# A change to a kernel

A Trainium2 kernel in raw Bass. Each change is traced through the code before it is run; then its result is given, and at the end why.

## The inputs

From the reference program:

~~~python
D_MODEL = 1024
BATCH = 1
SEQ = 256
DEPTH = 2
CHUNK = 64
N_A = DEPTH // 2
N_B = DEPTH - N_A
RET_HEADS = 4
RET_DK = D_MODEL // RET_HEADS
RET_DV = 2 * RET_DK
RET_V = RET_HEADS * RET_DV
MLA_HEADS = 8
QK_NOPE = 128
QK_ROPE = 64
V_HEAD = 128
Q_LORA = 256
KV_LORA = 128
Q_BLOCK = 128
N_EXPERTS = 16
N_GROUPS = 4
EXPERTS_PER_GROUP = N_EXPERTS // N_GROUPS
TOP_K = 2
D_EXPERT = 512
ROPE_THETA = 10000.0
EPS = 1e-6
kernel_name = "yoco_retention_mla_grouped_moe"
_drawn_inputs = setup_inputs
def setup_inputs(seed: int = 0) -> dict:
    key = jax.random.key(seed)
    ks = jax.random.split(key, 32)
    f32 = jnp.float32
    D = D_MODEL
    def nrm(k, shape, fan_in, mult=1.0):
        return jax.random.normal(k, shape, f32) * (mult * fan_in ** -0.5)
    def gain(k, shape):
        return 1.0 + 0.02 * jax.random.normal(k, shape, f32)
    offset = jax.random.randint(ks[2], (BATCH, 1), 0, 4096, dtype=jnp.int32)
    positions = offset + jnp.arange(SEQ, dtype=jnp.int32)[None, :]
    return {
        "x": jax.random.normal(ks[0], (BATCH, SEQ, D), f32),
        "c": jax.random.normal(ks[1], (BATCH, D), f32),
        "positions": positions,
        "w_mod": nrm(ks[3], (DEPTH, D, 6 * D), D, 0.5),
        "b_mod": 0.02 * jax.random.normal(ks[4], (DEPTH, 6 * D), f32),
        "norm_mix": gain(ks[5], (DEPTH, D)),
        "norm_ffn": gain(ks[6], (DEPTH, D)),
        "ret_w_in": nrm(ks[7], (N_A, D, 2 * D + 2 * RET_V), D),
        "ret_w_out": nrm(ks[8], (N_A, RET_V, D), RET_V),
        "w_mod_kv": nrm(ks[9], (D, 2 * D), D, 0.5),
        "b_mod_kv": 0.02 * jax.random.normal(ks[10], (2 * D,), f32),
        "norm_kv": gain(ks[11], (D,)),
        "mla_w_kv_a": nrm(ks[12], (D, KV_LORA + QK_ROPE), D),
        "mla_kv_norm": gain(ks[13], (KV_LORA,)),
        "mla_w_kv_b": nrm(ks[14], (KV_LORA, MLA_HEADS * (QK_NOPE + V_HEAD)), KV_LORA),
        "mla_w_q_a": nrm(ks[15], (N_B, D, Q_LORA), D),
        "mla_q_norm": gain(ks[16], (N_B, Q_LORA)),
        "mla_w_q_b": nrm(ks[17], (N_B, Q_LORA, MLA_HEADS * (QK_NOPE + QK_ROPE)), Q_LORA),
        "mla_w_o": nrm(ks[18], (N_B, MLA_HEADS * V_HEAD, D), MLA_HEADS * V_HEAD),
        "router_w": nrm(ks[19], (D, N_EXPERTS), D),
        "router_b": 0.01 * jax.random.normal(ks[20], (N_EXPERTS,), f32),
        "moe_w_gate": nrm(ks[21], (DEPTH, N_EXPERTS, D, D_EXPERT), D),
        "moe_w_up": nrm(ks[22], (DEPTH, N_EXPERTS, D, D_EXPERT), D),
        "moe_w_down": nrm(ks[23], (DEPTH, N_EXPERTS, D_EXPERT, D), D_EXPERT),
        "final_norm": gain(ks[24], (D,)),
    }
def setup_inputs(seed=0):
    import zlib
    import numpy as np
    out = dict(_drawn_inputs(seed))
    spreads = {}
    factors = {'b_mod_kv': 4.69,
     'norm_kv': 8.0,
     'mla_kv_norm': 8.0,
     'mla_q_norm': 8.0,
     'final_norm': 2.86}
    for name, (base, spread) in spreads.items():
        noise = np.random.default_rng([zlib.crc32(name.encode()), seed]).standard_normal(out[name].shape)
        drawn = base * np.exp(spread * noise) if base else spread * noise
        out[name] = __import__('jax').numpy.asarray(drawn.astype(out[name].dtype))
    for name, factor in factors.items():
        out[name] = (out[name] * factor).astype(out[name].dtype)
    return out
~~~

## The kernel

This version passes the check below. Parts that the changes do not touch are left out, as marked.

~~~python
from contextlib import ExitStack
import numpy as np
import concourse.bass as bass
from concourse import mybir
F32 = mybir.dt.float32
I32 = mybir.dt.int32
ALU = mybir.AluOpType
ACT = mybir.ActivationFunctionType
AX = mybir.AxisListType
P = 128
D = 1024
KT = D // P
# ... lines 13 to 34 left out
C_FREQ = C_ROW + 2 * P - 1
C_OVER = C_FREQ + 2
C_TOKEN = C_OVER + ROUNDS - 1
C_BACK = C_TOKEN + TT
C_DECAY = C_BACK + 2 * TT
NO_ROW = 1024
C_ALL = C_DECAY + RH * SEQ
def constants():
    c = np.zeros((P, C_ALL), np.float32)
    i = np.arange(P)
    c[:, C_IDENT:C_IDENT + P] = np.eye(P)
    c[:, C_TRI:C_TRI + P] = i[:, None] < i[None, :]
    c[:, C_ONES:C_ONES + P] = 1
    c[:, C_SLOT:C_SLOT + SLOTS] = np.arange(SLOTS) + 1
    c[:, C_OVER:C_OVER + ROUNDS - 1] = SLOTS * np.arange(1, ROUNDS) + 0.5
    c[:, C_TOKEN:C_TOKEN + TT] = 2 * (i[:, None] + P * np.arange(TT)) - NO_ROW
    c[:, C_BACK:C_BACK + 2 * TT] = (2 * (i[:, None, None] + P * np.arange(TT)[:, None]) + np.arange(2)).reshape(P, -1) - NO_ROW
    for e in range(NE):
        c[e::32, C_SUM4 + e] = 1
    c[:, C_ROW + P - 1] = 1
    j = np.arange(EG)
    c[:, C_EARLIER:C_EARLIER + EG * EG] = np.where(j[None, :] < j[:, None], -np.finfo(np.float32).tiny, 0).reshape(-1)
    c[:, C_FREQ] = 10000.0 ** (-i / P)
    c[:, C_FREQ + 1] = np.tile(10000.0 ** (-i[:HALF] / HALF), P // HALF)
    n = np.arange(SEQ)
    for h in range(RH):
        g = np.log1p(-(2.0 ** (-5.0 - h)))
# ... lines 62 to 73 stand in the diff
for _v, _w in enumerate(MODV):
    for _half in range(2 if _w in GATES or 2 * _v < FIRST_MOD else 1):
        FOLDED[(_v, _half)] = len(FOLDED) + 1
MOD_STORED = {}
for _v, _w in enumerate(MODV):
    for _half in range(2 if _w in GATES or 2 * _v < FIRST_MOD else 0):
        MOD_STORED[(_v, _half)] = len(MOD_STORED) + 1
FOLDED_ALL = [max(n for (w, _), n in FOLDED.items() if w == v) for v in range(len(MODV))]
N_ROWS, N_LATE = 15, 5
WIN = [0, 2, 1, 3] + [b for h in range(RH) for b in (4 + h, 8 + h)]
EARLY = 3
STREAM = [("mod", 0), ("mod", 1), ("win", 0), ("win", 1), ("win", 2), ("mod", 2), ("mod", 3)]
MODS_PER_ROUND = (0, 0, 0, 1, 2, 2, 2, 2, 2, 2, 2, 1)
ROUND_MODS = []
_m = FIRST_MOD
for _r in range(12):
    ROUND_MODS.append(list(range(_m, _m + MODS_PER_ROUND[_r])))
    _m += len(ROUND_MODS[-1])
    if _r >= EARLY:
        STREAM.append(("win", _r))
    if _r > EARLY:
        STREAM += [("mod", m) for m in ROUND_MODS[-1]]
    elif _r == EARLY:
        STREAM += [("mod", m) for m in range(FIRST_MOD, _m)]
assert _m == LATE_MOD
STREAM += [("wout", i) for i in range(4)]
N_RET = len(STREAM)
# ... lines 101 to 105 left out
MLA_ITEMS = [("kva", 0), ("qa", 0), ("kvb", 0), ("qb", 0)] + [("mod", m) for m in range(LATE_MOD, LATE_MOD + 6)]
MLA_ITEMS += [("wo0", 0), ("wo1", 0)] + [("mod", m) for m in range(LATE_MOD + 6, N_MOD)]
# ... lines 108 to 123 left out
def build_kernel(nc, t, out):
    with ExitStack() as ctx:
# ... lines 126 to 154 left out
        turned = sb("turned", [P, len(ROW_PAIRS), 2, KT])
# ... lines 156 to 243 left out
        bank = [ctx.enter_context(nc.psum_tensor(f"bank{i}", [P, 512], F32)) for i in range(8)]
# ... lines 245 to 276 left out
        mod_step, mod_sum, mod_folded, mod_stored = (
            sem(n) for n in ("mod_step", "mod_sum", "mod_folded", "mod_stored"))
# ... lines 279 to 319 left out
        def _(sp):
            def source(kind, n):
                if kind == "mod":
                    m, b = MODV[n // 2]
# ... lines 324 to 343 left out
            def load(i, src, halves=(0, 1)):
                if len(src.shape) == 4:
                    dst = slot(i).rearrange("p (a k n) -> p a k n", a=2, k=2)
                    for f in halves:
                        sp.dma_start(dst[:, f], src[:, f]).then_inc(landed[f][i % RING], 16)
# ... lines 349 to 351 left out
                for f in halves:
# ... lines 353 to 355 left out
                    sp.dma_start(dst[:, ks, ns], src[:, ks, ns]).then_inc(landed[f][i % RING], 16)
# ... lines 357 to 362 left out
            def released(i):
                kind, n = STREAM[i] if i < N_RET else MLA_ITEMS[i - MLA_AT]
                s, v = {"mod": (mod_sum, n + 1), "win": (win_done, 2 * n + 2), "wout": (wo_used, n + 1),
# ... lines 366 to 369 left out
                sp.wait_ge(s, v)
            sp.dma_start(rows[0:1, :], t["c"]).then_inc(small_in, 16)
            sp.dma_start(rows[1:13, :], t["b_mod"].rearrange("l (r c) -> (l r) c", c=D)).then_inc(small_in, 16)
            for tt in range(TT):
                sp.dma_start(h[:, tt, :], t["x"][0, tok(tt), :]).then_inc(x_in[tt], 16)
# ... lines 375 to 386 left out
            for i in range(AT[("win", EARLY)], N_RET):
                kind, n = STREAM[i]
                released(i - RING)
                load(i, source(kind, n))
            for l in range(2):
                base = MOE_AT[l]
                def fill(m, f):
                    w = matrix(l, m // 6, m % 6)
                    w = w[:, 4 * f:4 * f + 4, :] if m % 6 < 4 else w[:, f]
                    b = HOMES[l][m][0]
                    sp.dma_start(home(l, m, f), w).then_inc(landed[f][b] if b < RING else outside_in[f][b - RING], 16)
                def outside_down():
                    if l == 0:
                        sp.wait_ge(o_done, 2 * RH)
                    else:
                        sp.wait_ge(att_o, MH)
                    fill(4, 0)
                    fill(4, 1)
                    fill(5, 0)
                if l:
                    outside_down()
                for j in range(4):
                    released(base - RING + j)
                    fill(j, 0)
                    fill(j, 1)
                if l == 0:
# ... lines 413 to 420 stand in the diff
                    fill(6 + j, 1)
                sp.wait_ge(h_ready, 4 * l + 4)
                fill(5, 1)
# ... lines 424 to 429 stand in the diff
                        sp.wait_ge((S["gate_half"], S["gate_done"])[f], begun)
                    elif q % 6 < 4:
                        sp.wait_ge(S["up_done"], begun * 2)
                    else:
                        sp.wait_ge(S["down_done"], begun * 2)
                ended = []
                def begun_behind(pair):
                    if len(ended) == pair:
                        ended.append(sp.value_load(bounds[l][0:1, pair + 1:pair + 2], min_val=pair + 1, max_val=ROUNDS * PAIRS * (l + 1)))
                    return ended[pair]
                n = len(BUFFERS[l])
                for m in range(n, 6 * PAIRS, 2):
                    begun = begun_behind((m - n) // 6)
                    for f in range(2):
                        used(m - n, f, begun)
                        fill(m, f)
                        fill(m + 1, f)
                if l == 0:
                    for j, (kind, n) in enumerate(MLA_ITEMS):
                        if j < RING:
                            slot_of = (MLA_AT + j) % RING
                            q = max(m for m in range(6 * PAIRS) if HOMES[0][m][0] == slot_of)
                            used(q, 1, begun_behind(q // 6))
                        else:
                            released(MLA_AT + j - RING)
                        load(MLA_AT + j, source(kind, n))
            for tt in range(TT):
                sp.wait_ge(h_ready, 8 + tt + 1)
                sp.dma_start(out[0, tok(tt), :], acc[:, tt, :]).then_inc(stored, 16)
            sp.wait_ge(stored, 16 * TT)
        @block.tensor
        def _(pe):
# ... lines 462 to 465 left out
            def keep_warm(n, b):
                for _ in range(n):
                    pe.matmul(bank[b][:], ones, cst[:, 0:512], start=True, stop=True)
# ... lines 469 to 494 left out
                w = slot(i).rearrange("p (k n) -> p k n", k=KT)
                arrived(i)
                for k in range(KT):
                    g = 32 * (k % 4)
                    ins = pe.matmul(bank[4 + m][g:g + 32, :], cpad[:, k, :], w[:, k, :], start=(k < 4), stop=(k >= 4))
                ins.then_inc(mod_parts, 1)
            def mod_fold(m):
                pe.wait_ge(mod_sum, m + 1)
                v, f = divmod(m, 2)
                for j in range(4):
                    o = bank[(6, 6, 4, 5)[m]][:, 4 * f + j:4 * f + j + 1]
                    ins = pe.matmul(o, part[:, v, f * 512 + j * P:f * 512 + (j + 1) * P], ones[:, 0:1], start=True, stop=True)
                ins.then_inc(mod_folded, 1)
            def gate_sum(v, n, b=None):
                if b is None and (v > FIRST_MOD // 2 or n):
                    pe.wait_ge(mod_stored, MOD_STORED[(v, n)] - 1)
                b = bank[5] if b is None else b
                pe.matmul(b[:], ones, part[:, v % 2, n * 512:(n + 1) * 512], start=True, stop=True).then_inc(mod_folded, 1)
            def row_sum(v, b):
                pe.wait_ge(mod_sum, 2 * v + 2)
                at = C_ROW + P - 1 - ROW_OF[v][1]
                for g in range(2):
                    ins = pe.matmul(b[32 * g:32 * g + 32, :], cst[:, at:at + 32], part[:, v % 2, g * 512:(g + 1) * 512],
                                    start=(ROW_OF[v][1] == 0), stop=(ROW_OF[v][1] == 1))
                ins.then_inc(mod_folded, 1)
            def mod_gather(m):
                v, half = divmod(m, 2)
# ... lines 522 to 527 stand in the diff
                    gate_sum(v, 0)
                    return
                g, r = ROW_OF[v]
                if g and r == 0:
                    pe.wait_ge(rows_copied, g)
                row_sum(v, bank[4])
            def turn_ffn(g, b):
                pe.wait_ge(rows_copied, g + 1)
                for k in range(KT):
                    ins = pe.matmul(b[:, 2 * k:2 * k + 2], row_tile[g][:, (k % 4) * P:(k % 4 + 1) * P],
                                    ident[0:64, 32 * (k // 4):32 * (k // 4) + 2], start=True, stop=True)
                ins.then_inc(vecs_turned, 1)
            keep_warm(3, 7)
            for tt in range(TT):
                pe.wait_ge(y_ready, tt + 1)
                for k in range(KT):
                    ins = pe.transpose(bank[k // 2][:, (k % 2) * SEQ + tt * P:(k % 2) * SEQ + (tt + 1) * P],
                                       y[:, tt, k * P:(k + 1) * P], ident)
                    if tt == TT - 1 and k % 2 == 1:
                        ins.then_inc(y_turned, 1)
            pe.wait_ge(cols_copied, 2)
            pe.wait_ge(c_silu, 1)
            mod_parts_of(0)
            mod_fold(0)
            pe.wait_ge(gcol_copied, 3)
            mod_parts_of(1)
            mod_fold(1)
            keep_warm(2, 7)
# ... lines 556 to 590 left out
            for r in range(EARLY, 12):
# ... lines 592 to 598 left out
                elif r >= 6 and r % 2 == 0:
                    pe.wait_ge(v_copied, 2 * hd)
                elif r >= 6:
                    pe.wait_ge(o_norm, 2 * hd)
                if r < 4:
                    for b in range(2):
                        for f in range(2):
                            c = (2 * b + f) * P
                            for k in range(KT):
                                ins = pe.matmul(pair[b][:, f * SEQ:(f + 1) * SEQ], w[:, k, c:c + P], xnT[:, k, :],
                                                start=(k == 0), stop=(k == KT - 1))
                        ins.then_inc(win_done, 1)
                else:
                    for tt in range(TT):
                        for k in range(KT):
                            ins = pe.matmul(pair[tt][:], xnT[:, k, tok(tt)], w[:, k, :],
                                            start=(k == 0), stop=(k == KT - 1))
                        ins.then_inc(win_done, 1)
                if r >= 4 and r % 2 == 0:
                    if hd:
                        turn_head(hd - 1, 0)
                    pe.wait_ge(rope_done, 8)
                    if hd:
                        pe.wait_ge(inner_ready, 2 * hd)
                    for f in range(2):
                        pe.matmul(bank[6][:, 0:SEQ], kT[:, 2 * hd + f, 0:P], qT[:, 2 * hd + f, :],
                                  start=(f == 0), stop=(f == 1))
                    for f in range(2):
                        ins = pe.matmul(bank[6][:, SEQ:SEQ + P], kT[:, 2 * hd + f, P:SEQ], qT[:, 2 * hd + f, P:SEQ],
                                        start=(f == 0), stop=(f == 1))
                    ins.then_inc(ret_scores, 1)
# ... lines 630 to 636 stand in the diff
                if r >= 4 and r % 2 == 1:
                    pe.wait_ge(g_silu, 2 * hd + 2)
                    pe.wait_ge(v_copied, 2 * hd + 2)
                    pe.wait_ge(inner_ready, 2 * hd + 2)
                    v = vh[:, hd % 2]
                    pe.matmul(bank[2][:], inner[:, 0:P], v[:, 0, :], start=True, stop=True).then_inc(o_done, 1)
                    pe.matmul(bank[3][:], inner[:, P:SEQ], v[:, 0, :], start=True, stop=False)
                    pe.matmul(bank[3][:], inner[:, SEQ:SEQ + P], v[:, 1, :], start=False, stop=True).then_inc(o_done, 1)
            def wout(i, tt):
                it = AT[("wout", i)]
                w = slot(it).rearrange("p (k n) -> p k n", k=4)
                arrived(it)
                for n in range(2):
                    for kk in range(4):
                        ins = pe.matmul(bank[2 * tt + n][:], yT(4 * i + kk)[:, tok(tt)], w[:, kk, n * 512:(n + 1) * 512],
                                        start=(i == 0 and kk == 0), stop=(i == 3 and kk == 3))
                    if i == 3:
                        ins.then_inc(mix_done, 1)
                return ins
            pe.wait_ge(yT_copied, 6)
            wout(0, 0)
            wout(1, 0)
            turn_head(3, 0)
            pe.wait_ge(o_norm, 8)
            wout(0, 1).then_inc(wo_used, 1)
            turn_head(3, 1)
# ... lines 663 to 673 left out
            def experts(l):
# ... lines 675 to 683 left out
                    ins.then_inc(h_turned, 1)
                def logits_of(tt, f):
                    for k in range(4 * f, 4 * f + 4):
                        g = 32 * (k % 4)
                        ins = pe.matmul(bank[5][g:g + 32, tok(tt)], wrm[:, k, :], xnT[:, k, tok(tt)], start=(f == 0), stop=(f == 1))
                    return ins
                pe.wait_ge(fixed_copied, l + 1)
                pe.wait_ge(h_ready, 4 * l + 2)
                turn_h(0, 0)
                turn_h(0, 1)
                pe.wait_ge(h_ready, 4 * l + 3)
                turn_h(1, 0)
                pe.wait_ge(ht_act, 3 * l + 2)
                pe.wait_ge(h_ready, 4 * l + 4)
                turn_h(1, 1)
                pe.wait_ge(router_in, 48)
                pe.wait_ge(prep_ready, l + 1)
                logits_of(0, 0)
                logits_of(0, 1)
                pe.wait_ge(ht_dve, 2 * l + 1)
                logits_of(1, 0)
                pe.wait_ge(ht_dve, 2 * l + 2)
                pe.wait_ge(ht_act, 3 * l + 3)
                logits_of(1, 1).then_inc(logit_parts, 1)
                pe.wait_ge(parts_copied, l + 1)
                for tt in range(TT):
# ... lines 710 to 728 stand in the diff
                pe.wait_ge(table_ready, l + 1)
                if l == 0:
                    pe.sem_inc(S["info_done"], 1)
                def rounds(pair, begin, end, here, w, last=False):
                    chosen_slots = pick_last if last else pick
                    with pe.Fori(begin, end) as u:
                        pe.wait_ge(S["picked"], u + pair + (PAIRS - 1) * l + (0 if last else 1))
                        for k in range(KT):
                            for tt in range(TT):
                                ins = pe.matmul(bank[4 + k // 4][:, (k % 4) * P:(k % 4 + 1) * P],
                                                y[:, tt, k * P:(k + 1) * P], chosen_slots[:, tt, :],
                                                start=(tt == 0), stop=(tt == TT - 1))
                                if k == 0 and tt == 0 and not last:
                                    ins.then_inc(S["comb_done"], 4)
                            if k % 4 == 3:
                                ins.then_inc(S["gathered"], 1)
                        pe.wait_ge(S["yg_ready"], u * 2 + 2)
                        if last:
                            for tt in range(TT):
                                pe.transpose(bank[6][:, tok(tt)], pick_last[:, tt, :], ident)
                        for tt in range(TT):
                            ins = pe.matmul(bank[6][:, SEQ:SEQ + 4], chosen_slots[:, tt, :], table[:, tt, :, bass.ds(pair * 2, 2)],
                                            start=(tt == 0), stop=(tt == TT - 1))
                        ins.then_inc(S["info_done"], 1)
                        here(0, 0)
                        here(1, 0)
# ... lines 755 to 761 left out
                                ins = pe.matmul(bank[0][e * 64:(e + 1) * 64, :], xgT[:, k, e * 64:(e + 1) * 64],
                                                w(e, k), start=(k == 0), stop=(k == KT - 1))
                            if k == KT // 2 - 1:
                                ins.then_inc(S["gate_half"], 1)
                        ins.then_inc(S["gate_done"], 1)
                        for f in range(2):
                            here(2, f)
                            here(3, f)
                        def up(f, ks):
                            for k in ks:
                                for e in range(2):
                                    ins = pe.matmul(bank[1 + f][e * 64:(e + 1) * 64, 0:256],
                                                    xgT[:, k, e * 64:(e + 1) * 64],
                                                    w(2 + e, k)[:, f * 256:(f + 1) * 256],
                                                    start=(k == 0), stop=(k == KT - 1))
                            return ins
                        def turn_hidden(f):
                            pe.wait_ge(S["hid_ready"], u * 2 + f + 1)
                            for j in range(2):
                                ins = pe.transpose(bank[3 + f][:, j * P:(j + 1) * P],
                                                   hid[:, (2 * f + j) * P:(2 * f + j + 1) * P], ident)
                            ins.then_inc(S["hid_turned"], 1)
                        def down(n2, f):
                            for k in (2 * f, 2 * f + 1):
                                for e in range(2):
                                    ins = pe.matmul(bank[6 + n2][e * 64:(e + 1) * 64, :],
                                                    hidT[:, k, e * 64:(e + 1) * 64],
# ... lines 789 to 796 stand in the diff
                        up(1, range(KT // 2, KT)).then_inc(S["up_done"], 1)
                        here(4, 0)
                        here(5, 0)
                        pe.wait_ge(S["info_ready"], u + 1)
                        pe.wait_ge(S["hidT_act"], u + 1)
                        down(0, 0)
                        turn_hidden(1)
                        down(1, 0)
                        here(4, 1)
                        here(5, 1)
                        pe.wait_ge(S["hidT_dve"], u + 1)
                        for n2 in range(2):
                            down(n2, 1).then_inc(S["down_done"], 1)
                        if not last:
                            return
                        for n2 in range(2):
                            pe.wait_ge(S["yg_ready"], u * 2 + n2 + 3)
                            for tt in range(TT):
                                pe.matmul(bank[(2, 3, 0, 1)[2 * n2 + tt]][:], pickT[:, tt, :],
                                          yg[:, n2 * 512:(n2 + 1) * 512], start=True, stop=True).then_inc(S["comb_done"], 1)
                def landed_in(m, f):
                    b, n = HOMES[l][m]
                    pe.wait_ge(landed[f][b] if b < RING else outside_in[f][b - RING], 16 * n)
                def weight(m, k):
                    half = 4 if m % 6 < 4 else 2
                    return home(l, m, k // half)[:, k % half, :]
                def bound(at, least):
# ... lines 824 to 832 left out
            keep_warm(3, 7)
# ... lines 834 to 860 left out
            pe.wait_ge(mod_sum, LATE_MOD + 2)
            pe.wait_ge(kr_mult, 2)
            gate_sum(10, 0, mla_bank[5])
            gate_sum(10, 1, mla_bank[3])
# ... lines 865 to 875 left out
            for b in range(4):
                if b == 2:
                    pe.wait_ge(mod_stored, MOD_STORED[(10, 1)])
# ... lines 879 to 954 left out
            for i in range(2):
                w = item(f"wo{i}", 0).rearrange("p (k n) -> p k n", k=4)
                for tt in range(TT):
                    for n in range(2):
# ... lines 959 to 964 left out
                        elif tt == 1 and n == 1:
# ... lines 966 to 976 left out
        def _(act):
# ... lines 978 to 1025 left out
            def copy_rows(g, b):
                act.wait_ge(mod_folded, FOLDED_ALL[ROW_PAIRS[g][1]])
                if g == 2:
                    act.wait_ge(vecs_in, 64)
                    act.wait_ge(vecs_turned, 1)
                A(row_tile[g], b[0:64, :], ACT.Copy).then_inc(rows_copied, 1)
                act.wait_ge(rows_copied, g + 1)
                if g:
                    act.wait_ge(vecs_in, 32 * g)
                for r in range(2):
                    act.dma_start(turned[:, g, r, :], row_tile[g][r:64:32, :].rearrange("g (p k) -> g p k", k=KT)).then_inc(vecs_in, 16)
            def modulate_half(f):
                act.wait_ge(scales_ready, f + 1)
                act.wait_ge(mod_stored, 2 * f + 2)
# ... lines 1040 to 1044 left out
                act.wait_ge(y_turned, b + 1)
                A(xnT[:, 2 * b:2 * b + 2, :].rearrange("p k s -> p (k s)"), bank[b][:], ACT.Copy).then_inc(raw_act, 1)
            modulate_half(0)
            act.wait_ge(angles_ready, 2)
            A(trig[:, :, 1, :], rem, ACT.Sin).then_inc(trig_ready, 1)
            A(trig[:, :, 0, :], crem, ACT.Sin).then_inc(trig_ready, 1)
            modulate_half(1)
            late_loads()
            for r in range(12):
                hd = (r - 4) // 2
                if r >= 4 and r % 2 == 0:
                    for tt in range(TT):
                        act.wait_ge(win_done, 2 * r + tt + 1)
                        if hd >= 2:
                            act.wait_ge(o_done, 2 * (hd - 1))
                        A(vh[:, hd % 2, tt, :], bank[tt][:], ACT.Copy).then_inc(v_copied, 1)
                    if hd:
                        copy_head(hd - 1, 0)
                if r >= 4 and r % 2 == 1:
                    for tt in range(TT):
                        act.wait_ge(win_done, 2 * r + tt + 1)
                        if hd:
                            act.wait_ge(yh_ready, 2 * hd)
                        A(sg[:, tt, :].rearrange("p (k j) -> p j k", k=4), bank[2 + tt][:].rearrange("p (j k) -> p j k", k=4),
                          ACT.Silu).then_inc(g_silu, 1)
                if r >= 4 and r % 2 == 0 and hd:
                    copy_head(hd - 1, 1)
                if r >= 4 and r % 2 == 1:
                    act.wait_ge(o_var, hd + 1)
                    A(root[:, 0:2], var[:, 0:2], ACT.Sqrt).then_inc(o_root, 1)
                if r in (7, 9):
                    copy_rows(0 if r == 7 else 1, bank[4])
            copy_head(3, 0)
            copy_head(3, 1)
            copy_rows(2, bank[4])
            def experts(l):
                n = 1 + 2 * l
                def root_of(tt, sq, bias):
                    act.wait_ge(rt_sq, 3 * l + sq)
                    A(root[:, tt:tt + 1], msq[:, sq - 1:sq], ACT.Sqrt, bias=bias, scale=1.0 / D).then_inc(rt_root, 1)
                def copy_turned(b, q):
                    act.wait_ge(h_turned, 4 * l + q + 1)
                    A(xnT[:, 4 * (q % 2):4 * (q % 2) + 4, tok(q // 2)], bank[b][:].rearrange("p (k s) -> p k s", k=4), ACT.Copy).then_inc(ht_act, 1)
                act.wait_ge(h_ready, 4 * l + 2)
                A(y[:, 0, :], h[:, 0, :], ACT.Square, accum_out=msq[:, 0:1]).then_inc(rt_sq, 1)
                root_of(0, 1, eps[:])
                act.wait_ge(fixed_done, l + 1)
                A(fixed[:], bank[(4, 7)[l]][:, 0:NE], ACT.Copy).then_inc(fixed_copied, 1)
                act.wait_ge(h_ready, 4 * l + 3)
                A(y[:, 1, 0:512], h[:, 1, 0:512], ACT.Square, accum_out=msq[:, 1:2]).then_inc(rt_sq, 1)
                copy_turned(5, 0)
                copy_turned(6, 1)
                act.wait_ge(h_ready, 4 * l + 4)
                if l:
                    act.wait_ge(vecs_in, 128)
                    act.wait_ge(vecs_turned, 2)
                A(y[:, 1, 512:1024], h[:, 1, 512:1024], ACT.Square, accum_out=msq[:, 2:3]).then_inc(rt_sq, 1)
                act.wait_ge(rstd_ready, 3 * l + 2)
                root_of(1, 3, msq[:, 3:4])
                act.wait_ge(h_turned, 4 * l + 4)
                A(xnT[:, 6:8, tok(1)], bank[6][:, 0:2 * P].rearrange("p (k s) -> p k s", k=2), ACT.Copy).then_inc(ht_act, 1)
                act.wait_ge(logit_ready, l + 1)
# ... lines 1107 to 1186 left out
            copy_rows(3, mla_bank[6])
# ... lines 1188 to 1190 left out
        def _(dve):
# ... lines 1192 to 1231 left out
            def first_store(m):
                v, f = divmod(m, 2)
                b = 1 - f
                dve.wait_ge(mod_folded, m + 1)
                dve.tensor_tensor(modc[:, KT * b + 4 * v:KT * b + 4 * v + 4], bank[(6, 6, 4, 5)[m]][:, 4 * f:4 * f + 4],
                                  cols_n[:, 4 * v:4 * v + 4, 1 + b], ALU.add).then_inc(mod_stored, 1)
            def first_scales(f):
                k = slice(4 * f, 4 * f + 4)
                dve.wait_ge(mod_stored, 2 * f + 1)
                scale_steps.step(dve, dve.scalar_tensor_tensor(scale[:, 0, k], modc[:, KT + 4 * f:KT + 4 * f + 4], 1.0,
                                                               cols_n[:, k, 13], ALU.add, ALU.mult))
            def modulate_half(f):
                dve.wait_ge(mod_stored, 2 * f + 2)
# ... lines 1245 to 1248 left out
            for m in range(2):
                dve.wait_ge(mod_parts, m + 1)
                dve.tensor_copy(part[:, 0, m * 512:(m + 1) * 512], bank[4 + m][:]).then_inc(mod_sum, 1)
# ... lines 1252 to 1273 left out
            def mod_main(m, ks=(0, 1, 2, 3)):
# ... lines 1275 to 1278 left out
                if ks[0] == 0:
                    for f in range(2):
                        dve.wait_ge(landed[f][i % RING], 16 * (i // RING + 1))
                    if half == 0:
                        dve.wait_ge(mod_folded, FOLDED_ALL[v - 2])
# ... lines 1284 to 1293 left out
                if half == 0:
                    dve.sem_inc(mod_sum, 1)
                else:
                    ins.then_inc(mod_sum, 1)
            def gate_store(v, n, b=None):
                dve.wait_ge(mod_folded, FOLDED[(v, n)])
                dve.wait_ge(gb_in, 16 * (2 if GATES[MODV[v]] < 2 else 4))
                o = gate[:, GATES[MODV[v]], n * 512:(n + 1) * 512]
                b = bank[5] if b is None else b
                dve.tensor_tensor(o, b[:], o, ALU.add).then_inc(mod_stored, 1)
            def vectors(g, bias):
                c = (MOD_COL[0] + 3 * KT, MOD_COL[2], MOD_COL[1], MOD_COL[1] + 3 * KT)[g]
                dve.wait_ge(vecs_in, 32 * (g + 1))
                dve.tensor_tensor(modc[:, c:c + 16].rearrange("p (r k) -> p r k", r=2), turned[:, g], bias.rearrange("p k v -> p v k"),
                                  ALU.add).then_inc(vecs_ready, 1)
                dve.wait_ge(vecs_ready, g + 1)
            def ffn_vectors(l, b):
                dve.wait_ge(vecs_turned, l + 1)
                own.step(dve, dve.tensor_tensor(ffn_n[:, l], b[:, 0:16].rearrange("p (k r) -> p r k", r=2),
                                                cols_n[:, :, 4 + 6 * l:6 + 6 * l].rearrange("p k v -> p v k"), ALU.add))
            def router_prep(l):
                own.step(dve, dve.scalar_tensor_tensor(ffn_scale[:], ffn_n[:, l, 1], 1.0, gcol_n[:, :, 2 + l], ALU.add, ALU.mult))
                dve.wait_ge(router_in, 48)
                own.step(dve, dve.tensor_tensor(wrm[:], wr[:], ffn_scale[:].unsqueeze(2).to_broadcast([P, KT, 32]), ALU.mult))
                moved = cmp1[:, 0:KT * NE].rearrange("p (k e) -> p k e", e=NE)
                own.step(dve, dve.tensor_tensor(moved, wr[:, :, 0:NE], ffn_n[:, l, 0].unsqueeze(2).to_broadcast([P, KT, NE]), ALU.mult))
                dve.tensor_reduce(shifted[:], moved.rearrange("p k e -> p e k"), AX.X, ALU.add).then_inc(prep_ready, 1)
            def mod_store(m):
                v, half = divmod(m, 2)
# ... lines 1323 to 1329 stand in the diff
                w = slot(i).rearrange("p (k n) -> p k n", k=KT)
                o = part[:, 1, (m - 2) * 512:(m - 1) * 512]
                for k in range(KT):
                    if k % 4 == 0:
                        dve.wait_ge(landed[k // 4][i % RING], 16 * (i // RING + 1))
                    if k == 0:
                        ins = dve.tensor_scalar(o, w[:, k, :], cpad[:, k, 0:1], None, ALU.mult)
                    else:
                        ins = dve.scalar_tensor_tensor(o, w[:, k, :], cpad[:, k, 0:1], o, ALU.mult, ALU.add)
                    if k < KT - 1:
                        steps.step(dve, ins)
                ins.then_inc(mod_sum, 1)
            first_store(2)
            first_scales(1)
            first_store(3)
            modulate_half(1)
            for r in range(12):
                hd = (r - 4) // 2
                for m in ROUND_MODS[r]:
                    mod_main(m)
                if r < 4:
                    for b in range(2):
                        n = 2 * r + b
                        dve.wait_ge(win_done, n + 1)
                        dve.wait_ge(trig_ready, 2)
                        if n:
                            dve.wait_ge(rope_done, n)
# ... lines 1357 to 1410 left out
            def experts(l):
# ... lines 1412 to 1453 left out
                own.step(dve, dve.reciprocal(den[:], den[:]))
                own.step(dve, dve.tensor_tensor(combine, combine, den[:].unsqueeze(2).to_broadcast([P, TT, NE]), ALU.mult))
                dve.wait_ge(counted, l + 1)
                own.step(dve, dve.tensor_reduce(most[0:1, 0, :], bank[7][0:1, 0:NE].rearrange("p (g e) -> p g e", e=2), AX.X, ALU.max))
                over = cmp1[0:1, 0:PAIRS * (ROUNDS - 1)].rearrange("p (g r) -> p g r", g=PAIRS)
                own.step(dve, dve.tensor_tensor(over, most[0:1, 0, :].unsqueeze(2).to_broadcast([1, PAIRS, ROUNDS - 1]),
                                                cst[0:1, C_OVER:C_OVER + ROUNDS - 1].unsqueeze(1).to_broadcast([1, PAIRS, ROUNDS - 1]), ALU.is_gt))
                own.step(dve, dve.tensor_reduce(most[0:1, 1, :], over, AX.X, ALU.add))
                own.step(dve, dve.tensor_tensor_scan(boundf[:, 1:PAIRS + 1], cst[0:1, C_ONES:C_ONES + PAIRS], most[0:1, 1, :], boundf[:, 0:1],
                                                     ALU.add, ALU.add))
                dve.tensor_copy(bounds[l][0:1, :], boundf[:]).then_inc(bounds_ready, 1)
                dve.wait_ge(ranked, l + 1)
                dve.scalar_tensor_tensor(place[:].rearrange("p t e -> p (t e)"), bank[4][:, 0:2 * NE], 1.0,
                                         chosen[:].rearrange("p t e -> p (t e)"), ALU.add, ALU.mult).then_inc(placed, 1)
                for tt in range(TT):
                    ins = dve.scalar_tensor_tensor(table[:, tt, 0, :], rank[:, tt * NE:(tt + 1) * NE], cst[:, C_TOKEN + tt:C_TOKEN + tt + 1],
                                                   chosen[:, tt, :], ALU.add, ALU.mult)
                ins.then_inc(table_ready, 1)
                dve.wait_ge(placed, l + 1)
                four = [P, TT, 2, SLOTS]
                dve.tensor_tensor(pick.rearrange("p t (e s) -> p t e s", e=2), slots0.unsqueeze(1).unsqueeze(1).to_broadcast(four),
                                  place[:, :, 0:2].unsqueeze(3).to_broadcast(four), ALU.is_equal).then_inc(S["picked"], 1)
                chosen_last = chosen[:, :, NE - 2:NE]
                rank_last = rank[:].rearrange("p (t e) -> p t e", e=NE)[:, :, NE - 2:NE]
                two_last = cmp1[:, 0:4 * TT].rearrange("p (f t e) -> p f t e", f=2, t=TT)
                own.step(dve, dve.scalar_tensor_tensor(two_last[:, 0], rank_last, 0.5, chosen_last, ALU.is_lt, ALU.mult))
                own.step(dve, dve.scalar_tensor_tensor(two_last[:, 1], rank_last, 0.5, chosen_last, ALU.is_gt, ALU.mult))
# ... lines 1481 to 1489 stand in the diff
                    dve.sem_inc(S["h_added"], 1)
                def into_h(u):
                    for i in range(4):
                        n2, tt = i // 2, i % 2
                        a = h[:, tt, n2 * 512:(n2 + 1) * 512]
                        dve.wait_ge(S["comb_done"], u * 4 + i + 1)
                        dve.tensor_tensor(a, bank[(2, 3, 0, 1)[i]][:], a, ALU.add).then_inc(S["h_added"], 1)
                def round_of(u, last):
                    dve.wait_ge(S["gathered"], u * 2 + 1)
                    for k in range(4):
                        ins = dve.tensor_scalar(xgT[:, k, :], bank[4][:, tok(k)], scale[:, 1 + 2 * l, k:k + 1],
                                                modc[:, MOD_COL[l] + 24 + k:MOD_COL[l] + 25 + k], ALU.mult, ALU.add)
                        if k == 0 and not last:
                            ins.then_inc(S["h_added"], 4)
                    ins.then_inc(S["xg_dve"], 1)
                    dve.wait_ge(S["sil_ready"], u + 1)
                    for f in range(2):
                        s = slice(f * 256, (f + 1) * 256)
                        dve.wait_ge(S["up_done"], u * 2 + f + 1)
                        dve.tensor_tensor(hid[:, s].rearrange("p (k j) -> p j k", k=2), bank[1 + f][:, 0:256].rearrange("p (j k) -> p j k", k=2),
                                          sil[:, s].rearrange("p (j k) -> p j k", k=2), ALU.mult).then_inc(S["hid_ready"], 1)
                    dve.wait_ge(S["hid_turned"], u * 2 + 2)
                    dve.tensor_copy(hidT[:, 2:4, :], bank[4][:, 0:SEQ].rearrange("p (k s) -> p k s", k=2)).then_inc(S["hidT_dve"], 1)
                    dve.wait_ge(S["info_ready"], u + 1)
                    dve.wait_ge(S["scattered"], u * 16 + 16 * (l + 1))
                    dve.wait_ge(cleared, 64 * (l + 1))
# ... lines 1516 to 1555 left out
            gate_store(10, 0, mla_bank[5])
            gate_store(10, 1, mla_bank[3])
# ... lines 1558 to 1602 left out
            for m in range(24, N_MOD):
# ... lines 1604 to 1768 left out
~~~

## The check

Each version is built for the chip and then run in the instruction-level simulator with its race detector on. The run must end, and the outputs must be finite and agree with the reference within bounds. A version can fail by a data race, a semaphore race, a deadlock, NaN or inf, wrong values, a read of memory that it has not written, or a refusal by the build. The simulator fills memory that was never written with NaN and refuses most reads of bytes that still belong to an earlier tile.

## Change 1, to the kernel above

~~~diff
--- before.py
+++ after.py
@@ -62,12 +62,13 @@
         d = n[None, :] - i[:, None]
         c[:, C_DECAY + h * SEQ:C_DECAY + (h + 1) * SEQ] = np.where(d >= 0, np.exp(g * np.maximum(d, 0)), 0) * RDK ** -0.5
     return c
-MODV = [(0, 0), (0, 1), (0, 2), (0, 3), (0, 4), (0, 5), (2, 0), (2, 1)] + [(1, i) for i in range(6)]
+MODV = [(0, 0), (0, 1), (0, 2), (0, 3), (0, 4), (2, 0), (2, 1), (1, 0), (1, 1), (0, 5)] + [(1, i) for i in range(2, 6)]
+ROUTED_GATE = (9, 13)
 FIRST_MOD = 4
 N_MOD = 2 * len(MODV)
 MOD_COL = {0: 0, 1: 48, 2: 96}
 GATES = {(0, 2): 0, (0, 5): 1, (1, 2): 2, (1, 5): 3}
-ROW_PAIRS = [(3, 4), (6, 7), (8, 9), (11, 12)]
+ROW_PAIRS = [(3, 4), (5, 6), (7, 8), (11, 12)]
 ROW_OF = {v: (g, r) for g, pair in enumerate(ROW_PAIRS) for r, v in enumerate(pair)}
 LATE_MOD = 20
 FOLDED = {}
@@ -413,8 +414,6 @@
                     outside_down()
                     fill(8, 0)
                     fill(9, 0)
-                    sp.wait_ge(mod_folded, FOLDED_ALL[LATE_MOD // 2 - 1])
-                    fill(9, 1)
                 for j in range(2):
                     released(base - 2 + j)
                     fill(6 + j, 0)
@@ -424,6 +423,8 @@
                 if l == 0:
                     sp.wait_ge(logit_parts, 1)
                     fill(8, 1)
+                    sp.wait_ge(mod_folded, FOLDED_ALL[ROUTED_GATE[0]])
+                    fill(9, 1)
                 sp.wait_ge(bounds_ready, l + 1)
                 def used(q, f, begun):
                     if q % 6 < 2:
@@ -522,6 +523,8 @@
                 if half == 0:
                     if MODV[v - 1] in GATES and 2 * (v - 1) >= FIRST_MOD:
                         gate_sum(v - 1, 1)
+                    return
+                if v in ROUTED_GATE:
                     return
                 if MODV[v] in GATES:
                     pe.wait_ge(mod_sum, m + 1)
@@ -630,7 +633,7 @@
                 for m in ROUND_MODS[r]:
                     mod_gather(m)
                 if r == 9:
-                    pe.wait_ge(mod_stored, MOD_STORED[(5, 1)])
+                    pe.wait_ge(mod_stored, MOD_STORED[(2, 1)])
                     turn_ffn(0, bank[5])
                 if r >= 4 and r % 2 == 0 and hd:
                     turn_head(hd - 1, 1)
@@ -710,19 +713,16 @@
                     ins = pe.matmul(bank[6][:, tt * NE:(tt + 1) * NE], parts[:, tok(tt)],
                                     cst[:, C_SUM4:C_SUM4 + NE], start=True, stop=True)
                 ins.then_inc(logits, 1)
-                if l == 0:
-                    keep_warm(2, 7)
-                else:
-                    pe.wait_ge(mod_sum, N_MOD)
-                    gate_sum(13, 0, bank[1])
-                    gate_sum(13, 1, bank[2])
+                pe.wait_ge(mod_sum, 2 * ROUTED_GATE[l] + 2)
+                gate_sum(ROUTED_GATE[l], 0, bank[1])
+                gate_sum(ROUTED_GATE[l], 1, bank[2])
                 pe.wait_ge(chosen_ready, l + 1)
                 for tt in range(TT):
                     ins = pe.matmul(bank[7][:, 0:NE], ones, chosen[:, tt, :], start=(tt == 0), stop=(tt == 1))
                 ins.then_inc(counted, 1)
                 pe.matmul(bank[4][:, 0:TT * NE], tri, chosen[:].rearrange("p t e -> p (t e)"), start=True, stop=False)
                 pe.matmul(bank[4][:, NE:2 * NE], ones, chosen[:, 0, :], start=False, stop=True).then_inc(ranked, 1)
-                keep_warm(1 + l, 5)
+                keep_warm(2, 5)
                 pe.wait_ge(bounds_ready, l + 1)
                 second = pe.value_load(bounds[l][0:1, 1:2], min_val=1, max_val=ROUNDS * PAIRS * (l + 1))
                 pe.wait_ge(y_ready, 2 * n + 2)
@@ -789,8 +789,7 @@
                                                     w(4 + e, k)[:, n2 * 512:(n2 + 1) * 512],
                                                     start=(k == 0), stop=(k == 3))
                             return ins
-                        if l:
-                            pe.wait_ge(mod_stored, MOD_STORED[(13, 1)])
+                        pe.wait_ge(mod_stored, MOD_STORED[(ROUTED_GATE[l], 1)])
                         up(0, range(KT)).then_inc(S["up_done"], 1)
                         up(1, range(KT // 2))
                         turn_hidden(0)
@@ -1323,7 +1322,7 @@
                 if half == 0:
                     if MODV[v - 1] in GATES:
                         gate_store(v - 1, 1)
-                elif MODV[v] in GATES:
+                elif MODV[v] in GATES and v not in ROUTED_GATE:
                     gate_store(v, 0)
             for m in (2, 3):
                 i = AT[("mod", m)]
@@ -1481,9 +1480,8 @@
                 own.step(dve, dve.tensor_reduce(in_last[:].rearrange("p t f -> p f t"), two_last, AX.X, ALU.add))
                 own.step(dve, dve.tensor_tensor(in_last[:], in_last[:], cst[:, C_BACK:C_BACK + 2 * TT].rearrange("p (t f) -> p t f", f=2), ALU.mult))
                 dve.tensor_scalar(back_id[:], in_last[:], float(NO_ROW), None, ALU.add).then_inc(back_ready, 1)
-                if l:
-                    gate_store(13, 0, bank[1])
-                    gate_store(13, 1, bank[2])
+                gate_store(ROUTED_GATE[l], 0, bank[1])
+                gate_store(ROUTED_GATE[l], 1, bank[2])
                 dve.wait_ge(bounds_ready, l + 1)
                 if l == 0:
                     dve.sem_inc(S["yg_ready"], 2)
~~~

### Trace

1. The hunks in order.
 - Constants: `MODV` moves (0,5) to index 9, so (2,0),(2,1),(1,0),(1,1) become 5 to 8. `ROUTED_GATE=(9,13)` is new. `ROW_PAIRS` becomes (3,4),(5,6),(7,8),(11,12). `FOLDED`, `MOD_STORED` and `ROW_OF` follow from these.
 - SP: `fill(9,1)` moves behind `logit_parts`, and now waits on `FOLDED_ALL[ROUTED_GATE[0]]`.
 - PE `mod_gather`: a routed gate returns without a sum.
 - PE round 9: the wait before `turn_ffn(0, bank[5])` becomes `MOD_STORED[(2,1)]`.
 - PE experts: `gate_sum` into banks 1 and 2 in both layers, replacing `keep_warm(2,7)` for l=0; `keep_warm(2,5)` in both.
 - PE rounds: the `mod_stored` wait before `up` is unconditional.
 - DVE `mod_store`: skips a routed gate.
 - DVE experts: `gate_store` from banks 1 and 2 in both layers.

2. The counts. `FOLDED` is now v0: 1,2; v1: 3,4; v2: 5,6; v3: 7; v4: 8; v5: 9; v6: 10; v7: 11; v8: 12; v9: 13,14; v10: 15,16; v11: 17; v12: 18; v13: 19,20. PE would increment in that order, because v9 is summed in `experts(0)`, ahead of `gate_sum(10, ...)`. `MOD_STORED` gives (2,1)=6, v9=7,8, v10=9,10, v13=11,12, and the DVE stores run in the same order. The numbering is consistent.

3. Does moving `fill(9,1)` make SP wait on something PE does only after needing SP? It waits for `mod_folded` 14, made by PE's two `gate_sum` calls directly after `logits`. These wait for `mod_sum` 2*9+2=20, which is DVE's `mod_main(19)` in round 11. PE needs nothing from `fill(9,1)` before that point. The old wait was also on `FOLDED_ALL[9]`, so the home is still released by the last fold of v=9. This closes.

4. Which modulation item falls in which round? `MODS_PER_ROUND` is unchanged and starts at m=4: round 3 [4]; 4 [5,6]; 5 [7,8]; 6 [9,10]; 7 [11,12]; 8 [13,14]; 9 [15,16]; 10 [17,18]; 11 [19]. The end is 20, which is `LATE_MOD`, so the assert holds.

5. PE `mod_gather` by hand.
 - m=5: v=2 is a gate, `gate_sum(2,0)`. m=6: `gate_sum(2,1)`, waiting for `mod_stored` 5.
 - m=7: v=3, (g,r)=(0,0), `row_sum`. m=9: v=4, (0,1), `row_sum`; `mod_folded` becomes 8.
 - m=11, round 7: v=5. Formerly this was the gate (0,5). Now `ROW_OF[5]=(1,0)`, so `if g and r == 0: pe.wait_ge(rows_copied, g)` waits for `rows_copied` 1.
 - m=15, round 9: v=7, `ROW_OF[7]=(2,0)`, a wait for `rows_copied` 2.
 In the old order those waits stood at m=13 (v=6, round 8) and m=17 (v=8, round 10). Each has moved a round earlier.

6. Can `rows_copied` reach 1 while PE stands in round 7? The first increment is in ACT's `copy_rows(0, bank[4])`, called by `if r in (7, 9):` at the end of ACT's round 7. Its own `mod_folded` wait of 8 is met in PE's round 6. Ahead of it in the same ACT iteration stand, with hd=(7-4)//2=1, the two `Silu` copies waiting for `win_done` 15 and 16, then `act.wait_ge(o_var, hd + 1)`, that is `o_var` 2, before the `Sqrt` of `var[:, 0:2]`.

7. What makes `o_var` 2? The increment is in DVE lines left out. The printed waits fix its meaning: round 5 waits for 1 and reads both columns of `var`, round 7 for 2, round 9 for 3, round 11 for 4. This is one count per head, and the second belongs to head 1. Could two counts come from head 0 alone? Then round 5's wait for 1 would not cover both columns, and round 7 would read head 0's statistics while rooting for head 1, which does not fit a version that passes. The second count therefore stands for the variance of head 1's output.

8. Where does PE make head 1's output? In the round 7 branch `if r >= 4 and r % 2 == 1:`, which waits for `g_silu` 4, `v_copied` 4 and `inner_ready` 4, then writes banks 2 and 3 and brings `o_done` to 3 and 4. This branch stands after `for m in ROUND_MODS[r]: mod_gather(m)` on the same queue. PE issues its waits in program order; the reorder that the Trainium skill's TensorE page describes only pulls weight loads ahead of matmuls, which themselves stay in program order. The head 1 matmuls cannot pass a wait at `mod_gather(11)`.

9. The cycle in numbers. PE in round 7 has raised `win_done` to 16 and stands at `rows_copied` >= 1, with `o_done` at 2. ACT has done both `Silu` copies, `g_silu` 4, and stands at `o_var` >= 2, with `rows_copied` at 0. DVE can do `mod_main(11)` and `mod_main(12)`, but the variance of head 1 needs banks 2 and 3 from `o_done` 3 and 4. Is there another source of `rows_copied`? The printed code increments it only in `copy_rows`, whose calls are after round 7, after round 9, after `copy_head(3, 1)`, and in the MLA part. None can precede ACT's blocked wait. The cycle is closed on every schedule.

10. Could an earlier printed fault come first? Up to round 6 the items v=2, 3 and 4 have the same meaning, row pair and counts as before. The first changed behaviour is m=11 in round 7.

11. Remaining places, briefly. In `turn_ffn(0, bank[5])` the last earlier user of bank 5 in the gather path is `gate_sum(2,1)`, stored at `mod_stored` 6, which the new wait covers. Part slot 1 for v=9 is rewritten at v=11, whose `mod_main` waits for `FOLDED_ALL[9]`=14. Banks 1 and 2 in `experts(0)` are drained by `gate_store` before `up`, through `MOD_STORED[(9,1)]`=8. Their earlier `wout` readers are in left-out lines, though `h_ready` 4 on PE precedes. Round 9 would repeat the cycle: m=15 waits for `rows_copied` 2, while ACT waits for `o_var` 3.

12. Forecast: the routed-gate hunks trace cleanly, but renumbering moves the row pair (2,0),(2,1) to items 10 to 13 while ACT's copy of the first pair stays behind the head 1 root in round 7. PE and ACT would wait on each other through DVE. No timing avoids it, so a hang is expected before any other effect of the change.

Verdict before the run: it deadlocks (chance of passing: 4 in 100).

### Result

The version deadlocked.

~~~text
DeadlockException: Deadlock detected!
simulate(): machine quiescent with 16 timeline(s) still parked — deadlock:
  core 0 I-1020: parked on SemWait { wait: SyncWait { sync_type: semaphore, id: 148, ant_name: Some("rows_copied"), wait_mode: sem_ge_imm, wait_value: Some(1), wait_reg: None }, receive_overhead_ns: 12 }
  core 0 I-132: parked on SemWait { wait: SyncWait { sync_type: semaphore, id: 157, ant_name: Some("win_done"), wait_mode: sem_ge_imm, wait_value: Some(18), wait_reg: None }, receive_overhead_ns: 0 }
  core 0 I-3967: parked on SemWait { wait: SyncWait { sync_type: semaphore, id: 165, ant_name: Some("o_var"), wait_mode: sem_ge_imm, wait_value: Some(2), wait_reg: None }, receive_overhead_ns: 8 }
  core 0 I-4708: parked on SemWait { wait: SyncWait { sync_type: semaphore, id: 164, ant_name: Some("o_done"), wait_mode: sem_ge_imm, wait_value: Some(3), wait_reg: None }, receive_overhead_ns: 7 }
  core 0 I-5643: parked on SemWait { wait: SyncWait { sync_type: semaphore, id: 172, ant_name: Some("h_prod"), wait_mode: sem_ge_imm, wait_value: Some(1), wait_reg: None }, receive_overhead_ns: 35 }
[cut]
~~~

## Trying a fix

Steps 5 to 9 found it: `rows_copied` 1 is PE's wait at item 11, `o_var` 2 ACT's root, `o_done` 3 the missing head 1 output. The new `ROW_PAIRS` set it off. Both row copies must precede the odd rounds, ending rounds 6 and 8, which also cures round 9.

~~~diff
--- before.py
+++ after.py
@@ -1072,6 +1072,6 @@
                     act.wait_ge(o_var, hd + 1)
                     A(root[:, 0:2], var[:, 0:2], ACT.Sqrt).then_inc(o_root, 1)
-                if r in (7, 9):
-                    copy_rows(0 if r == 7 else 1, bank[4])
+                if r in (6, 8):
+                    copy_rows(0 if r == 6 else 1, bank[4])
             copy_head(3, 0)
             copy_head(3, 1)
~~~

PE folds items 9 and 13 in rounds 6 and 8, so `mod_folded` 8 and 10 arrive without ACT's next round, and the waits at items 11 and 15 are met. Copy order and counts stay the same. The earlier writes may meet a left-out alias of `row_tile`, and left-out readers of the routed gate may lack a wait in layer 0; both are less likely than a pass. Chance of passing: 77 in 100.

The patched version passed the check.

The run confirms that `rows_copied` reaches 1 and 2 in time and that the check finds no other fault; the patched version was not run on a chip. The patch cures the cycle and keeps every hunk. It puts ACT's later `Silu` copies behind the row copy. "Both row copies must precede the odd rounds" is too strong: gathering after the head matmuls in odd rounds is another place, untested.

## Why change 1 failed

PE waits in program order, so a wait may not rest on work that PE issues later. Before the change pair 1 began with v=6: its wait for `rows_copied` 1 stood at m=13 in round 8, and that of pair 2 for 2 at m=17 in round 10. Each came after the head output on which ACT's root depends.

A chip would hang too (not run): the waits are the kernel's own semaphores, and the Trainium skill's page on debugging hangs names unsatisfiable semaphore waits as a cause.

The trace in hindsight. Steps 5 to 9 decided it, and they hold. Step 7 inferred the meaning of `o_var`, whose increment is in left-out DVE lines, from the printed waits; the parked wait for `o_done` 3 supports it. Step 10 is loose: m=10, in round 6, already belongs to the renumbered v=5 and takes its weights from another entry of `MODV`, though no wait of PE changes before m=11. The repeat in round 9, placed in step 11, was never reached in the failing run; the patched version's round 8 copy removes it. Step 11's note on banks 1 and 2 rests partly on left-out lines, though the patched version keeps those hunks and passes.

To carry over. When a change renumbers items that a fixed schedule spreads over rounds, recompute for each item the round in which its waits now fall, and check that the engine meeting each wait can get there without work the waiting engine issues later.
